# A change to a kernel

A Trainium2 kernel in Tile. Each change is traced through the code before it is run; then its result is given, and at the end why.

## The inputs

From the reference program:

~~~python
D_MODEL = 1024
BATCH = 1
SEQ = 256
DEPTH = 2
GRID_W = 64
CTX_LEN = 256
N_EVEN = (DEPTH + 1) // 2
N_ODD = DEPTH // 2
HEAD_DIM = 64
BLK = 128
A_HEADS = 4
A_DIM = 128
A_WIDTH = A_HEADS * A_DIM
A_CHUNK = 64
B_HEADS = 8
B_KV = 2
B_WIN = 128
C_HEADS = 8
C_KV = 2
D_HEADS = 8
NA_ROWS = 8
NA_COLS = 16
MIX_WIDTH = A_WIDTH + B_HEADS * HEAD_DIM
D_FF = 2816
ROPE_THETA = 10000.0
EPS = 1e-6
NEG = -1e30
EVEN_SPLITS = (A_WIDTH, A_WIDTH, A_WIDTH, A_WIDTH, 4 * A_HEADS, B_HEADS * HEAD_DIM, B_KV * HEAD_DIM, B_KV * HEAD_DIM)
ODD_SPLITS = (C_HEADS * HEAD_DIM, C_KV * HEAD_DIM, C_KV * HEAD_DIM, D_HEADS * HEAD_DIM, D_HEADS * HEAD_DIM, D_HEADS * HEAD_DIM)
EVEN_COLS = sum(EVEN_SPLITS)
ODD_COLS = sum(ODD_SPLITS)
f32 = jnp.float32
PLE_DIM = 256
BLOCK = 128
N_MIXERS = 3
LN_EPS = 1e-5
DEEPNORM_ALPHA = (2 * DEPTH) ** 0.25
DEEPNORM_BETA = (8 * DEPTH) ** -0.25
A_GROUPS = ((128, 1), (512, 4), (2048, 16))
A_HEADS_2 = D_MODEL // HEAD_DIM
B_KV_HEADS = 2
C_N_SEL = 16
def setup_inputs(seed=0):
    out = dict(first_inputs(seed))
    for name, value in second_inputs(seed + 1).items():
        if name != "x":
            out[name + "_2"] = value
    return out
def setup_inputs(seed=0):
    import zlib
    import numpy as np
    out = dict(_drawn_inputs(seed))
    spreads = {}
    factors = {'ada_b': 2.951,
     'norm_g': 8.0,
     'ffn_conv_b': 8.0,
     'mlstm_head_g': 8.0,
     'swa_qk_g': 8.0,
     'swa_sink': 8.0,
     'gqa_qk_g': 8.0,
     'na_qk_g': 8.0,
     'na_rpb': 8.0,
     'b_sinks_2': 8.0}
    for name, (base, spread) in spreads.items():
        noise = np.random.default_rng([zlib.crc32(name.encode()), seed]).standard_normal(out[name].shape)
        drawn = base * np.exp(spread * noise) if base else spread * noise
        out[name] = jnp.asarray(drawn.astype(out[name].dtype))
    for name, factor in factors.items():
        out[name] = (out[name] * factor).astype(out[name].dtype)
    return out
~~~

## The kernel

This version passes the check below. Parts that the changes do not touch are left out, as marked.

~~~python
from contextlib import ExitStack
import numpy as np
import concourse.bacc as _bacc
import concourse.bass as bass
import concourse.tile as _tile
from concourse import mybir
from concourse._compat import with_exitstack
F32 = mybir.dt.float32
F32R = mybir.dt.float32r
BF16 = mybir.dt.bfloat16
AF = mybir.ActivationFunctionType
ALU = mybir.AluOpType
# ... lines 13 to 30 left out
R_SWA = 0
R_GQA = 128
# ... lines 33 to 35 left out
R_N = 408
# ... lines 37 to 40 left out
T_AXC = 1280
T_AXS = 1408
# ... lines 43 to 58 left out
def _tables():
# ... lines 60 to 72 left out
    cs = np.cos(ang)
    sn = np.sin(ang) * sgn
    for b in range(2):
        t[:, T_AXC + 64 * b:T_AXC + 64 * b + 64] = cs[128 * b:128 * b + 128]
        t[:, T_AXS + 64 * b:T_AXS + 64 * b + 64] = sn[128 * b:128 * b + 128]
# ... lines 78 to 89 left out
    sn = np.concatenate([-np.sin(an), np.sin(an)], -1)
    for b in range(2):
        o = 64 * b
        t[:, T_NC + o:T_NC + o + 64] = cn[128 * b:128 * b + 128]
        t[:, T_NS + o:T_NS + o + 64] = sn[128 * b:128 * b + 128]
        t[:, T_PC + o:T_PC + o + 64] = cn[pm[128 * b:128 * b + 128]]
        t[:, T_PS + o:T_PS + o + 64] = sn[pm[128 * b:128 * b + 128]]
    c = 63 - i % 64
    st = np.clip(c - 8, 0, 48)
# ... lines 99 to 111 left out
def _plan():
    p = []
    def cols(name, c0, cn=256, k0=0, kn=8, kind="g"):
        p.append((kind, name, k0, kn, c0, cn))
    def ada(l, j, c):
        cols(("ada_w", l), 1024 * j + 256 * c, kind=("a", l, j, c))
    def adas(l, js):
        return [(l, j, c) for j in js for c in range(4)]
# ... lines 120 to 138 left out
    def spread(extra, start, tail=0):
        q = list(extra)
        body = p[start:]
        del p[start:]
        for x in body:
            p.append(x)
            if len(q) > tail:
                ada(*q.pop(0))
        while q:
            ada(*q.pop(0))
    e = ("even_w_in", 0)
    for c in range(4):
        ada(0, 1, c)
        ada(0, 0, c)
    n = len(p)
    for c0 in (2576, 2064, 2320, 512, 768, 0, 256, 1024, 1280):
        cols(e, c0)
    spread(adas(0, (2, 4)), n)
    n = len(p)
    wout(0, 1)
    cols(e, 1536)
    cols(e, 1792)
    wout(0, 0)
# ... lines 162 to 175 stand in the diff
        for g in range(3):
            for s in range(3):
                cols(a, 3072 * g + 1024 * s + 256 * hg)
        cols(a, 9216 + 256 * hg)
    for half in range(2):
        for n in range(2):
            cols(("a_w_out_2", 0), 512 * n, 512, 4 * half, 4)
    cols(("ple_w_proj_2", 0), 0, 1024, 0, 2)
    for n in range(4):
        cols(("ple_w_gate_2", 0), 256 * n)
    b = ("b_w_in_2", 0)
    cols(b, 1024)
    for hg in range(4):
        cols(b, 256 * hg)
        cols(b, 1280 + 256 * hg)
# ... lines 191 to 201 left out
class _K:
# ... lines 203 to 221 left out
    def nm(self, s):
        self.n += 1
        return f"{s}_{self.n}"
    def psum(self, tag, shape, bufs=None):
        kw = {} if bufs is None else {"bufs": bufs}
        n = int(np.prod(shape[1:]))
        t = self.ps.tile([128, 512], F32, tag=tag, name=self.nm(tag), **kw)
# ... lines 229 to 242 left out
    def e(self, *shape):
        n = int(np.prod(shape))
        v = self.tm.tile([128, 512], F32, tag="e", name=self.nm("e"))[:, 0:n]
# ... lines 246 to 252 left out
    def ptile(self, tag):
        return self.ap.tile([128, 512], F32, tag=tag, name=self.nm(tag))
    def small(self, shape, tag):
        return self.sm.tile(list(shape), F32, tag=tag, name=self.nm(tag))
    def wraw(self):
        t = self.raw_p.tile([128, 2048], F32, tag="raw", name=self.nm("raw"))
# ... lines 259 to 261 left out
    def split(self, raw, kn, cn):
# ... lines 263 to 265 left out
        hi = p.tile([128, 1024], F32R, tag="hi", name=self.nm("whi"))
        lo = p.tile([128, 1024], F32R, tag="lo", name=self.nm("wlo"))
        nc.scalar.copy(hi, raw)
        if self.pool_lo and self.ws % self.pool_lo == 0:
            nc.gpsimd.scalar_tensor_tensor(lo, raw, 1.0, hi.bitcast(F32), op0=ALU.mult, op1=ALU.subtract)
# ... lines 271 to 273 left out
    def prefetch(self, n):
        while len(self.ready) < n and self.wi < len(self.plan):
            kind, name, k0, kn, c0, cn = self.plan[self.wi]
            raw = self.wraw()
            if kind != "g":
                self.ready.append((kind, raw.rearrange("p (k c) -> p k c", k=kn)))
                continue
            W = []
            for x, (a, ka, b, cb) in enumerate(_subs(kn, cn)):
                W.append(self.split(raw[:, 1024 * x:1024 * x + 1024], ka, cb) + (a, ka, b, cb))
            self.ready.append((kind, W))
    def w(self):
        while True:
            self.prefetch(1)
            kind, W = self.ready.pop(0)
            self.prefetch(self.lookahead)
            if kind == "g":
                return W
            self.ada(kind, W)
    def flush_ada(self):
        while True:
# ... lines 295 to 297 left out
            kind, W = self.ready.pop(0)
            self.ada(kind, W)
    def mm_t(self, out, W, s, X, k0, first, last):
        nc = self.nc
        hi, lo, a, ka = W[0:4]
# ... lines 303 to 308 left out
    def gemm_t(self, W, X, n, evac, k0=0, parts=None, hooks=()):
        sl = lambda m: slice(128 * m, 128 * m + 128)
        parts = parts or [(0, n)]
        if W[0][2] != W[1][2]:
            ms = W[0][5] // 128
            accs = [self.pg(128, n) for _ in range(ms)]
            for i, (a, b) in enumerate(parts):
                Xp = [t[:, :, a:b] for t in X]
                for x in range(2):
                    for m in range(ms):
                        self.mm_t(accs[m][:, a:b], W[x], sl(m), Xp, k0, x == 0, x == 1)
                        if x and i == len(parts) - 1:
                            evac(m, accs[m])
        else:
            hooks = list(hooks)
            for i, (a, b) in enumerate(parts):
                Xp = [t[:, :, a:b] for t in X]
                for x in range(2):
                    for m in range(W[x][5] // 128):
                        acc = self.pg(128, n)
                        self.mm_t(acc[:, a:b], W[x], sl(m), Xp, k0, True, True)
                        if len(parts) > 1:
                            evac(W[x][4] // 128 + m, acc, a, b)
                        else:
                            evac(W[x][4] // 128 + m, acc)
# ... lines 334 to 337 left out
    def gemm_n(self, W, X, tb, out):
        nc = self.nc
        s = slice(tb * 128, tb * 128 + 128)
        for x in range(2):
            hi, lo, a, ka = W[x][0:4]
# ... lines 343 to 347 left out
    def constants(self):
# ... lines 349 to 360 left out
        nc.vector.tensor_scalar(th, th, 0.5, 0.5, op0=ALU.mult, op1=ALU.add)
# ... lines 362 to 368 left out
        self.mhalf = cst.tile([128, 8], F32, name="mhalf")
        nc.vector.memset(self.mhalf, -0.5)
        self.H = [cst.tile([128, KD, 512], F32R, name=f"H{i}") for i in range(2)]
        self.rows = cst.tile([128, R_N], F32, name="rows")
# ... lines 373 to 381 left out
    def ada(self, kind, raw):
        nc = self.nc
        _, l, j, c = kind
# ... lines 385 to 393 left out
        red = self.small([128, 2, 2], "adr")
        nc.vector.tensor_reduce(red, tp.rearrange("p q (g m) -> p q m g", g=4)[:, :, 0:2, :], axis=AX.X, op=ALU.add)
        o = self.mod[l][:, j, :, 2 * c:2 * c + 2].rearrange("p t q -> p q t")
        a0 = C_ADAB + 48 * l + 8 * j + 2 * c
        nc.vector.tensor_tensor(o, red, self.cols[:, a0:a0 + 2].unsqueeze(2).to_broadcast([128, 2, 2]), op=ALU.add)
        if j in (1, 4):
            g = C_NG + 16 * l + 8 * (j // 3) + 2 * c
            nc.vector.scalar_tensor_tensor(o, o, 1.0, self.cols[:, g:g + 2].unsqueeze(2).to_broadcast([128, 2, 2]),
                                           op0=ALU.add, op1=ALU.mult)
    def stat(self, n, tag="o"):
        return [self.psum(tag, (128, n), 1 if tag == "o" else 2), n, 0, None]
    def stat_add(self, st, src, square=True):
# ... lines 406 to 411 left out
        st[3] = sq
# ... lines 413 to 429 left out
    def stat_bcast(self, cs, nb):
        bc = self.pt(128, 128 * nb)
        for b in range(nb):
            self.nc.tensor.matmul(bc[:, 128 * b:128 * b + 128], cs[:, b:b + 1].to_broadcast([128, 128]), self.ident,
                                  start=True, stop=True)
        return bc
    def stat_rstd(self, st, eps):
        return self.stat_bcast(self.stat_pow(self.stat_col(st), eps, st[1] // 128), st[1] // 128)
    def stat_pow(self, col, eps, nb):
        nc = self.nc
        cs = self.small([128, nb], "ncol")
        nc.vector.tensor_scalar(cs, col, eps, None, op0=ALU.add)
        rs = self.small([128, nb], "nrs")
        nc.gpsimd.tensor_tensor(rs, cs, self.mhalf[:, 0:nb], op=ALU.pow)
        return rs
    def sumsq_bcast(self, src, n, eps, square=True, rstd=True):
        st = self.stat(n)
        for k in range(KD):
            self.stat_add(st, src(k), square)
        if rstd:
            return self.stat_rstd(st, eps)
        cs = self.small([128, n // 128], "ncol")
        self.nc.vector.tensor_copy(cs, self.stat_col(st))
        return self.stat_bcast(cs, n // 128)
    def stats(self, segs):
        return {t: self.stat(b - a, "s" if t else "o") for a, b, t in segs}
# ... lines 456 to 468 stand in the diff
        t0, t1 = segs[0][0], segs[-1][1]
        n = t1 - t0
        for k in ks:
            xr = self.e(n)
            nc.vector.tensor_mul(xr, self.xt[:, k, t0:t1], bc)
            fu = self.e(n)
            for a, b, t in segs:
                sl = slice(a - t0, b - t0)
                A = self.mod[l][:, 3 * w + 1, t, k:k + 1]
                B = self.mod[l][:, 3 * w, t, k:k + 1]
                nc.scalar.activation(H[0][:, k, h0 + a - t0:h0 + b - t0], xr[:, sl], AF.Identity, bias=B, scale=A)
                nc.gpsimd.tensor_scalar(fu[:, sl], xr[:, sl], A, B, op0=ALU.mult, op1=ALU.add)
            nc.vector.tensor_sub(H[1][:, k, h0:h0 + n], fu, H[0][:, k, h0:h0 + n].bitcast(F32))
    def hilo(self, hi, lo, src, scale=None):
        nc = self.nc
# ... lines 484 to 486 left out
        else:
            nc.scalar.activation(hi, src, AF.Copy if isinstance(scale, float) else AF.Identity, scale=scale)
            nc.vector.scalar_tensor_tensor(lo, src, scale, hi.bitcast(F32), op0=ALU.mult, op1=ALU.subtract)
# ... lines 490 to 493 left out
def _mlstm_gates(K, hp, pool, agw, H):
# ... lines 495 to 498 left out
    ws = [K.ptile("P") for _ in range(3)] + [K.ptile("PT") for _ in range(3)]
# ... lines 500 to 502 left out
    rst = [K.e(512) for _ in range(2)]
# ... lines 504 to 506 left out
    nc.vector.scalar_tensor_tensor(e1, f, -1.0, f, op0=ALU.mult, op1=ALU.max)
# ... lines 508 to 514 left out
    nc.vector.tensor_tensor_scan(F[a], rst[0][a], lf[a], 0.0, ALU.mult, ALU.add)
    nc.vector.tensor_tensor_scan(F[b, ::-1], rst[0][b, ::-1], lf[b, ::-1], 0.0, ALU.mult, ALU.add)
    nc.vector.tensor_sub(E, li, F)
    nc.vector.tensor_tensor_scan(ML[a], rst[1][a], E[a], NEG, ALU.add, ALU.max)
    nc.vector.tensor_tensor_scan(ML[b, ::-1], rst[1][b, ::-1], E[b, ::-1], NEG, ALU.add, ALU.max)
    C = hp.tile([36, 4], F32, name="Cc")
    nc.vector.memset(C, 0.0)
    order = ((0, 1, 2, 3), (1, 0, 3, 2))
    last = (lambda blk: 128 * blk + 127, lambda blk: 128 * blk)
    for d, r in ((0, a), (1, b)):
        o = order[d]
        for p in range(3):
            e = last[d](o[p])
            nc.vector.scalar_tensor_tensor(C[r, o[p + 1]:o[p + 1] + 1], ML[r, e:e + 1], C[r, o[p]:o[p] + 1],
                                           F[r, e:e + 1], op0=ALU.max, op1=ALU.add)
    v = lambda t: t.rearrange("p (b s) -> p b s", b=4)
    nc.vector.tensor_tensor(v(M), v(ML), C.unsqueeze(2).to_broadcast([36, 4, 128]), op=ALU.max)
# ... lines 532 to 535 left out
    for i in range(4):
        for j in range(i + 1, 4):
            pairs[i, j] = n
            for d, r in ((0, a), (1, b)):
                o = order[d]
                src = E[r, 128 * o[i]:128 * o[i] + 128] if j == i + 1 else EX[n - 1][r]
                e = last[d](o[j - 1])
                nc.vector.tensor_scalar(EX[n][r], src, F[r, e:e + 1], None, op0=ALU.add)
# ... lines 544 to 554 left out
    nc.vector.tensor_scalar(nid, idn, -1.0, None, op0=ALU.mult)
    return dict(M=M, cols=cols, pairs=pairs, order=order, nid=nid)
def _mlstm_head(K, pool, h, st, qT, kT, vN, tri):
    nc = K.nc
    W = {}
    PT = []
    offs = []
    ord_pos = [{blk: p for p, blk in enumerate(o)} for o in st["order"]]
    for d in range(2):
        r = h + 32 * d
        nm = K.pt(128, 512)
        nc.tensor.matmul(nm, st["nid"][:, r:r + 1].to_broadcast([36, 128]), st["M"], start=True, stop=True)
        md = K.e(512)
        nc.vector.tensor_tensor(md.rearrange("p (b s) -> p b s", b=4), nm.rearrange("p (b s) -> p b s", b=4),
                                tri[d].unsqueeze(1).to_broadcast([128, 4, 128]), op=ALU.add)
        pos = ord_pos[d]
        Wt = pool.tile([128, 1280], F32, tag="wt", name=K.nm("wt"), bufs=4)
        off = {}
        n = 0
        for i in range(4):
            for j in range(4):
# ... lines 576 to 579 left out
                src = md if i == j else nm
# ... lines 581 to 583 left out
        W[d] = Wt
        offs.append(off)
    for i in range(4):
        t0 = 0 if i < 2 else 256
        S = K.pscore(128, 512 - t0)
        nc.tensor.matmul(S, kT[:, h, 128 * i:128 * i + 128], qT[:, h, t0:512], start=True, stop=True)
        for d in range(2):
            js = [j for j in range(4) if (i, j) in offs[d]]
            runs = []
            for j in js:
                if runs and runs[-1][1] == j:
                    runs[-1][1] = j + 1
                else:
                    runs.append([j, j + 1])
            for j0, j1 in runs:
                o = offs[d][i, j0]
                w = W[d][:, o:o + 128 * (j1 - j0)]
                nc.vector.tensor_mul(w, S[:, 128 * j0 - t0:128 * j1 - t0], w)
    hn = pool.tile([128, 4, 128], F32, tag="hn", name=K.nm("hn"), bufs=2)
    ssq = K.small([128, 4], "hss")
    for j in range(4):
        o = K.pscore(128, 2, 129) if j % 2 else K.po(128, 2, 129)
        for d in range(2):
            iis = [i for i in range(4) if (i, j) in offs[d]]
            for x, i in enumerate(iis):
                f = offs[d][i, j]
                nc.tensor.matmul(o[:, d], W[d][:, f:f + 128], vN[:, i, h, :], start=(x == 0), stop=(x == len(iis) - 1))
        dn = K.small([128, 2], "dn")
        nc.vector.scalar_tensor_tensor(dn, o[:, :, 128], -1.0, st["cols"][:, 10 + j, h:h + 33:32], op0=ALU.mult,
                                       op1=ALU.max)
        nc.vector.tensor_tensor(dn, o[:, :, 128], dn, op=ALU.max)
        rc = K.small([128, 2], "drc")
        nc.vector.reciprocal(rc, dn)
        nc.scalar.activation(hn[:, j], o[:, 0, 0:128], AF.Identity, scale=rc[:, 0:1])
        nc.vector.scalar_tensor_tensor(hn[:, j], o[:, 1, 0:128], rc[:, 1:2], hn[:, j], op0=ALU.mult, op1=ALU.add)
        junk = pool.tile([128, 128], F32, tag="junk", name=K.nm("junk"), bufs=2)
        nc.scalar.activation(junk, hn[:, j], AF.Square, accum_out=ssq[:, j:j + 1])
    ms = K.small([128, 4], "hms")
    nc.vector.tensor_scalar(ms, ssq, 1.0 / 128.0, EPS, op0=ALU.mult, op1=ALU.add)
    rs = K.small([128, 4], "hrs")
    nc.gpsimd.tensor_tensor(rs, ms, K.mhalf[:, 0:4], op=ALU.pow)
    nc.vector.tensor_mul(hn, hn, rs.unsqueeze(2).to_broadcast([128, 4, 128]))
# ... lines 626 to 636 left out
def _score(K, out, q, k, stop=True):
    K.nc.tensor.matmul(out, q[0], k[0], start=True, stop=False)
    K.nc.tensor.matmul(out, q[1], k[1], start=False, stop=stop)
def _rms8(K, ps, n, mul=None):
# ... lines 641 to 643 left out
    ss = K.small([128, n], "qss")
    nc.vector.tensor_reduce(ss, sq, axis=AX.X, op=ALU.add)
    ms = K.small([128, n], "qms")
    if mul == "eighth":
        nc.vector.tensor_scalar(ms, ss, 64.0 * EPS, None, op0=ALU.add)
    else:
        nc.vector.tensor_scalar(ms, ss, 1.0 / 64.0, EPS, op0=ALU.mult, op1=ALU.add)
    return ms
def _pow(K, out, ms, n):
    K.nc.gpsimd.tensor_tensor(out, ms, K.mhalf[:, 0:n], op=ALU.pow)
# ... lines 654 to 658 left out
def _gain_tables(K, pool, g, cs, sn, name):
# ... lines 660 to 665 left out
    nc.vector.tensor_mul(C, cs, g.unsqueeze(1).to_broadcast([128, 2, 64]))
    nc.vector.tensor_mul(S, sn, gs.unsqueeze(1).to_broadcast([128, 2, 64]))
    return C, S
def _attn_pair(K, pr, nk, q, k, vv, ocol, scale=None, nscale=None, nsink=None, sink=None, masks=None, bias=None,
# ... lines 670 to 672 left out
    nb = K.small([128, 2], "nb")
    l = K.small([128, 2], "ls")
    rc = K.small([128, 2], "rc")
# ... lines 676 to 679 left out
    else:
        s2 = None
        S = [K.pscore(128, nk) for _ in range(2)]
# ... lines 683 to 692 left out
    if s2 is not None:
        nc.vector.tensor_reduce(nb, s2, axis=AX.X, op=ALU.max, negate=neg)
    else:
        for e in range(2):
            nc.vector.tensor_reduce(nb[:, e:e + 1], S[e], axis=AX.X, op=ALU.max, negate=neg)
    if scale is not None:
        nc.vector.tensor_mul(nb, nb, nscale)
    if nsink is not None:
        nc.vector.tensor_tensor(nb, nb, nsink, op=ALU.min)
    P = [K.ptile("P")[:, 0:nk] for _ in range(2)]
    for e in range(2):
        sc = 1.0 if scale is None else scale[:, e:e + 1]
        nc.scalar.activation(P[e], S[e], AF.Exp, bias=nb[:, e:e + 1], scale=sc, accum_out=l[:, e:e + 1])
    if nsink is not None:
        es = K.small([128, 2], "es")
        nc.vector.tensor_add(es, nb, sink)
# ... lines 709 to 713 left out
def _normalise(K, P, rc):
    nc = K.nc
    nc.vector.tensor_scalar(P[0], P[0], rc[:, 0:1], None, op0=ALU.mult)
    nc.gpsimd.tensor_scalar(P[1], P[1], rc[:, 1:2], 0.0, op0=ALU.mult, op1=ALU.add)
def _pv(K, P, kb, vv, ocol, ident):
# ... lines 719 to 727 left out
    else:
        PT = []
        for e in range(2):
            PT.append(K.ptile("PT")[:, 0:128 * kb].rearrange("p (b q) -> p b q", b=kb))
# ... lines 732 to 741 left out
def _layer0(K):
    nc, tc = K.nc, K.tc
    cols, rows = K.cols, K.rows
    segs = ((0, 256, 1), (256, 512, 0))
    with tc.tile_pool(name="h0", bufs=1) as hp, ExitStack() as es:
        H = K.H
        with tc.tile_pool(name="raw0", bufs=8) as rp:
# ... lines 749 to 757 left out
            nc.scalar.copy(bc, K.rstd(segs))
            K.lookahead = 0
            agw = K.split(agw, 8, 128)
            for c in range(5):
                if c < 4:
                    for _ in range(2):
                        K.ada(*K.ready.pop(0))
                if c:
                    K.modulate(0, 0, segs, H, bc, 0, (2 * c - 2, 2 * c - 1))
            K.lookahead = 1
            K.prefetch(1)
            nc.sync.dma_start(rows, K.aps["rows"].partition_broadcast(128))
        pool = es.enter_context(tc.tile_pool(name="l0", bufs=1))
        if K.stop == "h0":
            K.dump("h0", H[0].bitcast(F32)), K.dump("h0l", H[1].bitcast(F32))
            return
        kT = pool.tile([128, 4, 512], F32, name="kT")
        qT = pool.tile([128, 4, 512], F32, name="qT")
        mixb = [pool.tile([128, 4, 512], F32R, name=f"mixb{i}") for i in range(2)]
        with tc.tile_pool(name="att0", bufs=3) as ap, tc.tile_pool(name="swa", bufs=1) as sp:
            K.ap = ap
# ... lines 779 to 785 stand in the diff
            nc.gpsimd.tensor_copy(idb, K.ident)
            nsink = sp.tile([128, 8], F32, name="nsink")
            nc.vector.tensor_scalar(nsink, rows[:, R_SINK:R_SINK + 8], -1.0, None, op0=ALU.mult)
            for pr in range(4):
                o = K.po(128, 4, 128)
                kvh = pr // 2
                h2 = slice(2 * pr, 2 * pr + 2)
                for t in range(4):
                    nk = 256 if t < 2 else 512
                    masks = None if t < 2 else (((384, swm[0]),) if t == 2 else ((256, swm[1]),))
                    _attn_pair(K, pr, nk,
                               lambda e: [q["T"][e][:, pr, 128 * t:128 * t + 128]] * 2,
                               lambda e: [x[:, kvh, 0:nk] for x in kv["kT"]],
                               lambda e, b: kv["v"][:, b, 64 * kvh:64 * kvh + 64], o[:, t],
                               q["r"][:, t, h2], q["nr"][:, t, h2], nsink[:, h2],
                               rows[:, R_SINK + 2 * pr:R_SINK + 2 * pr + 2], masks, idm=idb)
                K.hilo(mixb[0][:, pr], mixb[1][:, pr], o.rearrange("p t q -> p (t q)"))
        for T, s in ((kT, 128.0 ** -0.5), (qT, 1.0)):
            for c in range(2):
                K.gemm_t(K.w(), H, 512, lambda m, g: nc.scalar.activation(T[:, 2 * c + m], g, AF.Copy, scale=s))
        with tc.tile_pool(name="mls", bufs=1) as mp:
            vN = mp.tile([128, 4, 4, 129], F32, name="vN")
            nc.gpsimd.memset(vN[:, :, :, 128:129], 1.0)
            for c in range(2):
                W = K.w()
                for t in range(2):
                    g = K.pg(128, 2, 256)
                    for b in range(2):
                        K.gemm_n(W, H, 2 * t + b, g[:, b])
# ... lines 815 to 818 left out
            for h in range(4):
                _mlstm_head(K, mp, h, st, qT, kT, vN, tri)
            hg2 = mp.tile([128, 4], F32, name="hg2")
            nc.vector.tensor_scalar(hg2, cols[:, C_HG:C_HG + 4], 0.5, None, op0=ALU.mult)
            _wout(K, 0, mixb, segs)
            def gate(h, g):
                ta = K.e(512)
                nc.scalar.activation(ta, g, AF.Tanh, scale=0.5)
                nc.vector.scalar_tensor_tensor(qT[:, h], ta, 1.0, qT[:, h], op0=ALU.add, op1=ALU.mult)
# ... lines 828 to 835 left out
            st = K.stats(segs)
            _wout(K, 0, mixa, segs, 0, ((256, 512), (0, 256)), st, K.norm(st[0], 0, 1, segs[1], 256))
# ... lines 838 to 841 left out
    return _ffn(K, 0, segs, st, K.stats)
# ... lines 843 to 852 left out
def _wout(K, l, mix, segs, k0=0, parts=None, st=None, hooks=()):
    nc = K.nc
    t0 = segs[0][0]
    def evac(m, g, lo=0, hi=512):
        for a, b, t in segs:
            if a - t0 < lo or b - t0 > hi:
                continue
            x = K.xt[:, m, a:b]
            nc.vector.scalar_tensor_tensor(x, g[:, a - t0:b - t0], K.mod[l][:, 2, t, m:m + 1], x, op0=ALU.mult,
                                           op1=ALU.add)
            if st:
                K.stat_add(st[t], x)
    for c in range(2):
        K.gemm_t(K.w(), mix, segs[-1][1] - t0, lambda m, g, *r: evac(4 * c + m, g, *r), k0, parts if c else None,
                 hooks if c else ())
def _ffn(K, l, segs, st, nxt=None):
    nc, tc, cols = K.nc, K.tc, K.cols
    t0, n = segs[0][0], segs[-1][1] - segs[0][0]
    ns = n // 256
    with tc.tile_pool(name=f"f{l}", bufs=1) as pool, tc.tile_pool(name=f"fw{l}", bufs=3) as wx:
        H = [h[:, :, t0:t0 + n] for h in K.H]
        split = len(segs) > 1
        for h in K.norm(st[segs[0][2]], l, 1, segs[0], t0):
# ... lines 876 to 879 left out
        nc.vector.tensor_scalar(hw[:, 0:3], cw[:, :, 22:44], 0.5, None, op0=ALU.mult)
        nc.vector.tensor_scalar(hw[:, 3], cb[:, 22:44], 0.5, None, op0=ALU.mult)
        def conv(g, w0, w1, w2, b):
# ... lines 883 to 886 left out
            nc.vector.scalar_tensor_tensor(yv[:, :, 1:], gv[:, :, :-1], w0, yv[:, :, 1:], op0=ALU.mult, op1=ALU.add)
            nc.vector.scalar_tensor_tensor(yv[:, :, :-1], gv[:, :, 1:], w2, yv[:, :, :-1], op0=ALU.mult, op1=ALU.add)
            return y
        parts = {}
        K.wx = wx
        def glu(f, Gh, Gl, fi, gate, val):
            th = K.e(n)
            nc.scalar.activation(th, gate, AF.Tanh, scale=0.5)
            nc.vector.scalar_tensor_tensor(gate, th, 1.0, gate, op0=ALU.add, op1=ALU.mult)
            nc.vector.tensor_mul(val, gate, val)
            K.hilo(Gh[:, fi], Gl[:, fi], val)
        def up(i):
            f0, fn = FPARTS[i]
            G = pool.tile([128, 2, 4, n], F32R, tag="G", name=K.nm("G"), bufs=2)
# ... lines 901 to 908 left out
                    val = conv(g, hw[:, 0, f:f + 1], hw[:, 1, f:f + 1], hw[:, 2, f:f + 1], hw[:, 3, f:f + 1])
                    glu(f, G[:, 0], G[:, 1], 2 * s + m, gates[m], val)
                first = ((256, 512), (0, 256)) if split and i == 0 and s == 0 else None
                K.gemm_t(K.w(), H, n, eg, 0, first)
                K.gemm_t(K.w(), H, n, ev)
        def down(i, st=None):
            fn = FPARTS[i][1]
            def evac(m, g, lo=0, hi=512):
                for a, b, t in segs:
                    if a - t0 < lo or b - t0 > hi:
                        continue
                    x = K.xt[:, m, a:b]
                    nc.vector.scalar_tensor_tensor(x, g[:, a - t0:b - t0], K.mod[l][:, 5, t, m:m + 1], x,
                                                   op0=ALU.mult, op1=ALU.add)
                    if st:
                        K.stat_add(st[t], x)
# ... lines 925 to 931 stand in the diff
                down(i - 1)
        K.lookahead = 0
        nst = nxt(segs) if nxt else None
        down(len(FPARTS) - 1, nst)
        K.lookahead = 1
        K.wx = None
# ... lines 938 to 950 stand in the diff
        nc.scalar.copy(v[:, 2 * t:2 * t + 2], ps[:, :, 128:256])
        kr = K.e(2, 2, 64)
        pk = ps[:, :, 0:128].rearrange("p b (h d) -> p b h d", h=2)
        nc.scalar.copy(kr, pk)
        k4 = kr.rearrange("p b h d -> p (b h) d")
        ms = _rms8(K, k4, 4)
        _pow(K, rk[:, t], ms, 4)
        rb = rk[:, t].unsqueeze(2).to_broadcast([128, 4, 64])
        nc.vector.tensor_mul(k4, k4, rb)
        out = K.e(2, 2, 2, 64)
        if t == 0:
            for x in range(2):
                nc.vector.tensor_mul(out[:, :, :, x], kr, g.unsqueeze(1).unsqueeze(1).to_broadcast([128, 2, 2, 64]))
        else:
            sw = K.e(2, 2, 64)
            vv = lambda t_: t_.rearrange("p b h (g x f) -> p (b h g) x f", x=2, f=16)
            nc.vector.tensor_copy(vv(sw)[:, :, ::-1, :], vv(kr))
            nc.vector.tensor_mul(kr, kr, C.unsqueeze(2).to_broadcast([128, 2, 2, 64]))
            nc.vector.tensor_mul(sw, sw, S.unsqueeze(2).to_broadcast([128, 2, 2, 64]))
            for x in range(2):
                nc.vector.tensor_add(out[:, :, :, x], kr, sw)
        tp = K.pt(128, 2, 2, 128)
        for b in range(2):
            for h in range(2):
                nc.tensor.transpose(tp[:, h, b], out[:, b, h].rearrange("p x d -> p (x d)"), K.ident)
        sl = slice(256 * t, 256 * t + 256)
        K.hilo(kT[0][:, :, sl], kT[1][:, :, sl], tp.rearrange("p h b q -> p h (b q)"))
    return dict(kT=kT, v=v)
def _q_gqa(K, pool, H, g, cs, sn, tbs):
    nc = K.nc
    C, S = _gain_tables(K, pool, g, cs, sn, K.nm("qg"))
    r = pool.tile([128, 4, 8], F32, name=K.nm("qr"))
    nr = pool.tile([128, 4, 8], F32, name=K.nm("qnr"))
    nt = 128 * (tbs[-1] + 2 - tbs[0])
    T = [pool.tile([128, 4, nt], F32R, name=K.nm("qT2")) for _ in range(2)]
    for c in range(2):
        W = K.w()
        for t0 in tbs:
            ps = K.pg(128, 2, 256)
            for b in range(2):
                K.gemm_n(W, H, t0 + b, ps[:, b])
            p8 = ps.rearrange("p b (h d) -> p (b h) d", d=64)
# ... lines 993 to 1003 stand in the diff
                nc.vector.tensor_mul(q.rearrange("p b (h d) -> p (b h) d", d=64), p8,
                                     g.unsqueeze(1).to_broadcast([128, 8, 64]))
            else:
                sw = _swap(K, ps.rearrange("p b c -> p (b c)"), 8, 16)
                s4 = sw.rearrange("p (b h d) -> p b h d", b=2, d=64)
                bc = lambda t_: t_.unsqueeze(2).to_broadcast([128, 2, 4, 64])
                nc.vector.tensor_mul(q4, p4, bc(C))
                nc.vector.tensor_mul(s4, s4, bc(S))
                nc.vector.tensor_add(q4, q4, s4)
            tp = K.pt(128, 2, 2, 128)
            for b in range(2):
                for x in range(2):
                    nc.tensor.transpose(tp[:, x, b], q[:, b, 128 * x:128 * x + 128], K.ident)
            o = 128 * (t0 - tbs[0])
            _stack_q(K, [x[:, 2 * c:2 * c + 2, o:o + 256] for x in T], tp.rearrange("p x b q -> p x (b q)"))
    return dict(T=T, r=r, nr=nr)
def _layer1(K, st):
    nc, tc, rows = K.nc, K.tc, K.rows
    segs = ((0, 256, 1), (256, 512, 0))
    lat = ((256, 512, 0),)
    with tc.tile_pool(name="l1", bufs=1) as pool, \
            tc.tile_pool(name="att1", bufs=3) as ap:
        K.ap = ap
        H = K.H
        for h in K.norm(st[1], 1, 0, segs[0], 0):
            h()
        axc = K.table(T_AXC, 128, pool, "axc1").rearrange("p (b d) -> p b d", b=2)
        axs = K.table(T_AXS, 128, pool, "axs1").rearrange("p (b d) -> p b d", b=2)
        J = K.table(T_J, 128, pool, "J")
# ... lines 1033 to 1048 stand in the diff
            o = K.po(128, 2, 128)
            kvh = pr // 2
            h2 = slice(2 * pr, 2 * pr + 2)
            for t in range(2):
                _attn_pair(K, pr, 512,
                           lambda e: [q["T"][e][:, pr, 128 * t:128 * t + 128]] * 2,
                           lambda e: [x[:, kvh] for x in kv["kT"]],
                           lambda e, b: kv["v"][:, b, 64 * kvh:64 * kvh + 64], o[:, t],
                           q["r"][:, 2 + t, h2], q["nr"][:, 2 + t, h2])
            K.hilo(mix[0][:, pr], mix[1][:, pr], o.rearrange("p t q -> p (t q)"))
        kg = pool.tile([128, 64], F32, name="nkg")
        nc.vector.tensor_mul(kg, rows[:, R_NA:R_NA + 64], rows[:, R_NA + 64:R_NA + 128])
        kT = [pool.tile([128, 4, 512], F32R, name=f"nkT{i}") for i in range(2)]
        qT = [pool.tile([128, 8, 256], F32R, name=f"nqT{i}") for i in range(2)]
        for kind in range(3):
            for c in range(2):
                W = K.w()
                for t in ((0, 1) if kind < 2 else (1,)):
                    ps = K.pg(128, 2, 256)
                    for b in range(2):
                        K.gemm_n(W, H, 2 * t + b, ps[:, b])
# ... lines 1070 to 1075 left out
                    ms = _rms8(K, p8, 8, "eighth" if kind == 2 else None)
                    rr = K.small([128, 8], "rr")
                    _pow(K, rr, ms, 8)
                    if kind == 0:
                        x = K.e(2, 256)
                        x8 = x.rearrange("p b (h d) -> p (b h) d", d=64)
                        nc.vector.tensor_mul(x8, p8, rr.unsqueeze(2).to_broadcast([128, 8, 64]))
                        nc.vector.tensor_mul(x8, x8, kg.unsqueeze(1).to_broadcast([128, 8, 64]))
                        tp = K.pt(128, 2, 2, 128)
                        for b in range(2):
                            for y in range(2):
                                nc.tensor.transpose(tp[:, y, b], x[:, b, 128 * y:128 * y + 128], K.ident)
                        _stack_q(K, [y[:, 2 * c:2 * c + 2, 256 * t:256 * t + 256] for y in kT],
                                 tp.rearrange("p x b q -> p x (b q)"))
                        continue
                    r4 = rr.rearrange("p (b h) -> p b h", b=2)
                    def wr(o, hs):
                        for z in range(2):
                            nc.vector.tensor_tensor(o[:, :, :, z], p4[:, :, hs],
# ... lines 1095 to 1103 stand in the diff
                           lambda e: [x[:, 2 * pr + e, 128 * t:128 * t + 128] for x in qT],
                           lambda e: [kT[e][:, pr]] * 2,
                           lambda e, b: K.xt[:, 2 * b + pr // 2, 128 * (pr % 2) + 64 * e:128 * (pr % 2) + 64 * e + 64],
                           o[:, 0], bias=lambda e: (256, nb[t][:, 2 * pr + e].rearrange("p k c -> p (k c)")),
                           ident=J)
                sl = slice(128 - 128 * t, 256 - 128 * t)
                K.hilo(mix[0][:, 4 + pr, sl], mix[1][:, 4 + pr, sl], o[:, 0])
        if K.stop == "mix1":
            K.dump("mix1", mix[0].bitcast(F32)), K.dump("mix1l", mix[1].bitcast(F32))
            return
        _wout(K, 1, mix, lat)
        st = K.stats(lat)
        _wout(K, 1, mix, lat, 4, None, st)
        K.flush_ada()
    _ffn(K, 1, lat, st)
def _stack_k(K, dst, write, perm=None):
# ... lines 1120 to 1129 left out
def _ln_gate(K, i, y, x1, X1, pool, dst):
# ... lines 1131 to 1135 left out
    for k in range(KD):
# ... lines 1137 to 1140 left out
        nc.gpsimd.tensor_scalar(x1[:, k], y[:, k], g, b, op0=ALU.mult, op1=ALU.add)
        nc.vector.tensor_sub(X1[1][:, k], x1[:, k], X1[0][:, k].bitcast(F32))
    pp = _ple_proj(K, pool, i)
    def evac(m, g):
        th = K.e(256)
        nc.scalar.activation(th, g, AF.Tanh, scale=0.5)
        nc.vector.scalar_tensor_tensor(th, th, 1.0, pp[:, m], op0=ALU.add, op1=ALU.mult)
# ... lines 1148 to 1150 left out
def _rope2(K, ps, C, S, parts=False):
# ... lines 1152 to 1156 left out
    bc = lambda t_: t_.unsqueeze(2).to_broadcast([128, 2, 4, 64])
# ... lines 1158 to 1163 left out
def _tables2(K, pool, oc, os_, scale, name):
    nc = K.nc
    r = []
    for o, n in ((oc, "c"), (os_, "s")):
        t = K.table(o, 128, pool, name + n, bufs=1)
        q = pool.tile([128, 128], F32, name=name + n + "q", bufs=1)
        nc.vector.tensor_scalar(q, t, scale, None, op0=ALU.mult)
        r.append((q.rearrange("p (b d) -> p b d", b=2), t.rearrange("p (b d) -> p b d", b=2)))
# ... lines 1172 to 1179 left out
def _silu2(K, W, H, dst):
    nc = K.nc
    def evac(m, g):
        th = K.e(256)
        nc.scalar.activation(th, g, AF.Tanh, scale=0.5)
        nc.vector.scalar_tensor_tensor(dst[:, m], th, 1.0, g, op0=ALU.add, op1=ALU.mult)
    K.gemm_t(W, H, 256, evac)
# ... lines 1187 to 1190 left out
def _wout2(K, mix, x, y):
    nc = K.nc
    def evac(half, m, g):
        if half == 0:
            nc.vector.scalar_tensor_tensor(y[:, m], x[:, m], ALPHA, g, op0=ALU.mult, op1=ALU.add)
# ... lines 1196 to 1200 left out
def _block2a(K):
    nc, tc = K.nc, K.tc
    with tc.tile_pool(name="a2", bufs=1) as pool, tc.tile_pool(name="aw", bufs=2) as wx, ExitStack() as es:
        K.wx = wx
        qp = es.enter_context(tc.tile_pool(name="a2q", bufs=2))
        K.ap = es.enter_context(tc.tile_pool(name="att2", bufs=3))
        xp = pool.tile([128, KD, 256], F32, name="xp")
        H = [h[:, :, 0:256] for h in K.H]
        for k in range(KD):
            src = K.xt[:, k, 256:512].rearrange("p (c b a) -> p a b c", a=4, b=4)
            nc.gpsimd.tensor_scalar(xp[:, k].rearrange("p (a b c) -> p a b c", a=4, b=4), src, 1.0, 0.0,
                                    op0=ALU.mult, op1=ALU.add)
# ... lines 1213 to 1217 left out
        def gemms(hg):
            qT = [qp.tile([128, 2, 256], F32, tag=f"qTa{i}", name=K.nm("qTa"), bufs=1) for i in range(2)]
            kT = [qp.tile([128, 2, 256], F32, tag=f"kTa{i}", name=K.nm("kTa"), bufs=1) for i in range(2)]
            qS = [qp.tile([128, 2, 256], F32R, tag=f"qS{i}", name=K.nm("qS")) for i in range(2)]
            kS = [qp.tile([128, 4, 256], F32R, tag=f"kS{i}", name=K.nm("kS")) for i in range(2)]
            v = [qp.tile([128, 2, 256], F32, tag=f"va{i}", name=K.nm("va"), bufs=1 if i else 2) for i in range(3)]
            for g in range(3):
                for s in range(3):
                    W = K.w()
                    ps = K.pg(128, 2, 256)
                    for b in range(2):
                        K.gemm_n(W, H, b, ps[:, b])
                    if s == 2:
                        nc.scalar.activation(v[g], ps, AF.Copy, scale=0.5)
                    else:
                        q, q2 = _rope2(K, ps, cq if s == 0 else ck, sq if s == 0 else sk, g == 0 and s == 1)
                        if g:
                            _tpose4(K, (qT if s == 0 else kT)[g - 1], q)
                        elif s:
                            def wr(o, hs):
                                for z in range(2):
                                    nc.vector.tensor_add(o[:, :, :, z], q[:, :, hs], q2[:, :, hs])
# ... lines 1240 to 1248 left out
            return qT, kT, qS, kS, v
        def attn(hg, qT, kT, qS, kS, v):
            for pr in range(2):
                o = K.po(128, 2, 128)
                for t in range(2):
                    P = [K.ptile("P") for _ in range(2)]
                    nb = K.small([128, 2], "nb")
                    l = K.small([128, 2], "ls")
                    rc = K.small([128, 2], "rc")
                    for e in range(2):
# ... lines 1259 to 1262 left out
                        for g in range(2):
                            nc.tensor.matmul(S[:, 256 + 128 * g:384 + 128 * g], qT[g][r, pr, ts], kT[g][r, pr, ts],
                                             start=True, stop=True)
                        Sm = K.e(512)
                        nc.vector.tensor_tensor_reduce(Sm, S, mk[:, t], 1.0, 3e38, ALU.add, ALU.min, nb[:, e:e + 1])
                        nc.scalar.activation(P[e], Sm, AF.Exp, bias=nb[:, e:e + 1], scale=-1.0,
# ... lines 1269 to 1274 left out
                kt = 2 * hg + pr
                _gated(K, o.rearrange("p t q -> p (t q)"), zs[:, kt], mx[0][:, kt], mx[1][:, kt])
# ... lines 1277 to 1283 left out
        K.wx = None
        pool2 = es.enter_context(tc.tile_pool(name="a2b", bufs=1))
        _wout2(K, mx, xp, y)
        _ln_gate(K, 0, y, xp, H, pool2,
                 lambda m, a, b: nc.vector.tensor_tensor(
                     K.xt[:, m, 256:512].rearrange("p (c b a) -> p a b c", a=4, b=4),
                     a.rearrange("p (a b c) -> p a b c", a=4, b=4),
                     b.rearrange("p (a b c) -> p a b c", a=4, b=4), op=ALU.add))
    K.dump("x2a", K.xt)
def _block2b(K):
    nc, tc, rows = K.nc, K.tc, K.rows
    with tc.tile_pool(name="b2", bufs=1) as pool, tc.tile_pool(name="b2q", bufs=2) as qp, \
            tc.tile_pool(name="att3", bufs=4) as ap, tc.tile_pool(name="bw", bufs=2) as wx:
        K.ap = ap
        K.wx = wx
        H = [h[:, :, 256:512] for h in K.H]
# ... lines 1300 to 1308 left out
        nc.vector.tensor_scalar(nsink, rows[:, R_BSINK:R_BSINK + 16], -1.0, None, op0=ALU.mult)
        zs = pool.tile([128, KD, 256], F32, name="zsb")
        mx = [h[:, :, 0:256] for h in K.H]
        W = K.w()
        ps = K.pg(128, 2, 256)
        for b in range(2):
            K.gemm_n(W, H, b, ps[:, b])
# ... lines 1316 to 1322 left out
        bc = lambda t_: t_.unsqueeze(2).to_broadcast([128, 2, 2, 64])
# ... lines 1324 to 1328 left out
        kT = [pool.tile([128, 2, 256], F32R, name=f"kTb{i}") for i in range(2)]
# ... lines 1330 to 1333 left out
        K.hilo(kT[0], kT[1], tp.rearrange("p h b q -> p h (b q)"))
        def gemms(hg):
            ps = K.pg(128, 2, 256)
            W = K.w()
            for b in range(2):
                K.gemm_n(W, H, b, ps[:, b])
            q, _ = _rope2(K, ps, cq, sq)
            qT = [qp.tile([128, 2, 256], F32R, tag=f"qTb{i}", name=K.nm("qTb")) for i in range(2)]
# ... lines 1342 to 1348 left out
        def attn(hg, qT):
            for pr in range(2):
                o = K.po(128, 2, 128)
                kt = 2 * hg + pr
                kvh = kt // 4
                h2 = slice(2 * kt, 2 * kt + 2)
                for t in range(2):
                    nk = 128 + 128 * t
                    _attn_pair(K, pr, nk,
                               lambda e: [qT[e][:, pr, 128 * t:128 * t + 128]] * 2,
                               lambda e: [x[:, kvh, 0:nk] for x in kT],
                               lambda e, b: v[:, b, 64 * kvh:64 * kvh + 64], o[:, t],
                               nsink=nsink[:, h2], sink=rows[:, R_BSINK + 2 * kt:R_BSINK + 2 * kt + 2],
                               masks=((0, m0),) if t == 0 else ((0, m1),), idm=idb)
                _gated(K, o.rearrange("p t q -> p (t q)"), zs[:, kt], mx[0][:, kt], mx[1][:, kt])
# ... lines 1364 to 1377 left out
def kernel_body(ctx: ExitStack, tc: _tile.TileContext, aps, out, stop=None, dbg=None):
    K = _K(ctx, tc, aps, out, stop, dbg)
    K.constants()
    st = None
    for name, f in (("l0", _layer0), ("l1", lambda K: _layer1(K, st)), ("a", _block2a), ("b", _block2b)):
        r = f(K)
        st = r if name == "l0" else None
        if stop in (name, "h0", "mix0", "xm0", "mix1") and (stop == name or stop[-1] == name[-1]):
# ... lines 1386 to 1388 left out
def _layout(i):
    i = {k: np.asarray(v) for k, v in i.items()}
    out = {}
    kt = lambda a: np.ascontiguousarray(a.reshape(-1, 128, a.shape[-1]).transpose(1, 0, 2))
    x = np.concatenate([i["ctx"][0], i["x"][0]], 0)
    out["xt"] = kt(np.ascontiguousarray(x.T))
    out["ct"] = kt(np.stack([i["c"][0], i["c_ctx"]], -1))
# ... lines 1396 to 1402 left out
    out["agw"] = kt(agw)
# ... lines 1404 to 1406 left out
    out["rows"] = np.concatenate([i[n].reshape(-1) for n in ("swa_qk_g", "gqa_qk_g", "na_qk_g", "swa_sink",
# ... lines 1408 to 1411 left out
    out["p"] = np.stack([kt(np.ascontiguousarray(p[l].T)) for l in range(2)])
# ... lines 1413 to 1435 left out
~~~

## The check

Each version is built for the chip and then run in the instruction-level simulator with its race detector on. The run must end, and the outputs must be finite and agree with the reference within bounds. A version can fail by a data race, a semaphore race, a deadlock, NaN or inf, wrong values, a read of memory that it has not written, or a refusal by the build. The simulator fills memory that was never written with NaN and refuses most reads of bytes that still belong to an earlier tile. Tile gives a tile its slot at its first write; tiles of one tag take their slots in the order in which the code first writes them, while other ready work may be reordered; a deadlock over slots is found when the kernel is built.

## Change 1, to the kernel above

~~~diff
--- before.py
+++ after.py
@@ -162,14 +162,15 @@
     spread(adas(0, (3,)) + adas(0, (5,)), n, 2)
     n = len(p)
     ffn(0)
-    spread(adas(1, (1, 0, 2, 4, 3)), n, 2)
+    late = adas(1, (2, 4, 3, 5))
+    spread(adas(1, (1, 0)) + late[:12], n, 1)
     o = ("odd_w_in", 0)
+    n = len(p)
     for c0 in (512, 0, 256, 1280, 1536, 1792, 2048, 768, 1024):
         cols(o, c0)
-    n = len(p)
     wout(1, 0)
     wout(1, 1)
-    spread(adas(1, (5,)), n, 2)
+    spread(late[12:], n, 2)
     ffn(1)
     a = ("a_w_in_2", 0)
     for hg in range(4):
@@ -456,13 +457,13 @@
     def rstd(self, segs):
         t0, t1 = segs[0][0], segs[-1][1]
         return self.sumsq_bcast(lambda k: self.xt[:, k, t0:t1], t1 - t0, EPS)
-    def norm(self, st, l, w, seg, h0):
+    def norm(self, st, l, w, seg, h0, pad=0):
         v = {}
         nb = st[1] // 128
         return [lambda: self.stat_flush(st),
                 lambda: v.update(c=self.stat_col(st)),
                 lambda: v.update(r=self.stat_pow(v["c"], EPS, nb)),
-                lambda: v.update(b=self.stat_bcast(v["r"], nb)),
+                lambda: v.update(b=self.stat_bcast(v["r"], nb))] + [lambda: None] * pad + [
                 lambda: self.modulate(l, w, (seg,), self.H, v["b"], h0)]
     def modulate(self, l, w, segs, H, bc, h0=0, ks=range(KD)):
         nc = self.nc
@@ -779,7 +780,7 @@
             st = _mlstm_gates(K, hp, pool, agw, H)
             axc = K.table(T_AXC, 128, sp, "axc").rearrange("p (b d) -> p b d", b=2)
             axs = K.table(T_AXS, 128, sp, "axs").rearrange("p (b d) -> p b d", b=2)
-            kv = _kv_gqa(K, sp, K.w(), H, rows[:, R_SWA + 64:R_SWA + 128], axc, axs, 4)
+            kv = _kv_gqa(K, sp, K.w(), H, rows[:, R_SWA + 64:R_SWA + 128], axc, axs, (0, 1))
             q = _q_gqa(K, sp, H, rows[:, R_SWA:R_SWA + 64], axc, axs, (0, 2))
             swm = [K.table(o, 128, sp, n, BF16) for o, n in ((T_SW1, "sw1"), (T_SW2, "sw2"))]
             idb = hp.tile([128, 128], BF16, name="idb")
@@ -925,7 +926,7 @@
             cuts = ((256, 512), (0, 256)) if split and fn < 4 else None
             for c in range(2 if fn == 4 else 1):
                 K.gemm_t(K.w(), parts[i], n, lambda m, g, *r: evac(4 * c + m, g, *r), 0, cuts,
-                         K.norm(st[0], l + 1, 0, segs[1], 256) if st else ())
+                         K.norm(st[0], l + 1, 0, segs[1], 256, 3) if st else ())
         for i in range(len(FPARTS)):
             up(i)
             if i:
@@ -938,13 +939,14 @@
         K.flush_ada()
     K.dump(f"x{l}", K.xt)
     return nst
-def _kv_gqa(K, pool, W, H, g, cs, sn, ntb):
+def _kv_gqa(K, pool, W, H, g, cs, sn, order):
     nc = K.nc
     C, S = _gain_tables(K, pool, g, cs, sn, K.nm("kg"))
     v = pool.tile([128, 4, 128], F32, name=K.nm("v"))
-    kT = [pool.tile([128, 2, 512], F32R, name=K.nm("kT2")) for _ in range(2)]
+    kt = pool.tile([128, 2048], F32R, tag="kT2", name=K.nm("kT2"))
+    kT = [kt[:, 1024 * i:1024 * i + 1024].rearrange("p (h k) -> p h k", h=2) for i in range(2)]
     rk = pool.tile([128, 2, 4], F32, name=K.nm("rk"))
-    for t in range(2):
+    for t in order:
         ps = K.pg(128, 2, 256)
         for b in range(2):
             K.gemm_n(W, H, 2 * t + b, ps[:, b])
@@ -993,11 +995,10 @@
             p4 = ps.rearrange("p b (h d) -> p b h d", d=64)
             ms = _rms8(K, p8, 8, "eighth")
             hs = slice(4 * c, 4 * c + 4)
-            rr = K.small([128, 8], "rr")
-            _pow(K, rr, ms, 8)
-            rv = rr.rearrange("p (b h) -> p b h", b=2)
-            nc.vector.tensor_copy(r[:, t0:t0 + 2, hs], rv)
-            nc.vector.tensor_scalar(nr[:, t0:t0 + 2, hs], rv, -1.0, None, op0=ALU.mult)
+            rv = r[:, t0:t0 + 2, hs]
+            nc.gpsimd.tensor_tensor(rv, ms.rearrange("p (b h) -> p b h", b=2), K.mhalf.rearrange("p (b h) -> p b h", b=2),
+                                    op=ALU.pow)
+            nc.gpsimd.tensor_scalar(nr[:, t0:t0 + 2, hs], rv, -1.0, 0.0, op0=ALU.mult, op1=ALU.add)
             q = K.e(2, 256)
             q4 = q.rearrange("p b (h d) -> p b h d", d=64)
             if t0 == 0:
@@ -1033,16 +1034,18 @@
         nam = K.table(T_NAM, 64, pool, "nam")
         rp = K.aps["rpb"]
         def load_bias(t):
-            nb = pool.tile([128, 8, 4, 64], F32, tag="nab", name=K.nm("nab"))
+            nb = pool.tile([128, 2048], F32R, tag="nab" if t == 0 else "kT2", name=K.nm("nab")).bitcast(F32)
+            nb = nb.rearrange("p (h k c) -> p h k c", h=8, k=4)
             for r in range(2):
                 for kr in range(4):
                     src = bass.AP(rp.tensor, rp.offset + (2 * t + r + kr + 4) * 31 - 48, [[1, 64], [465, 8], [1, 64]])
                     nc.sync.dma_start(nb[64 * r:64 * r + 64, :, kr], src)
-            v = nb.rearrange("p h k c -> p (h k) c")
-            nc.gpsimd.tensor_tensor(v, v, nam.unsqueeze(1).to_broadcast([128, 32, 64]), op=ALU.add)
+            for h in range(0, 8, 2):
+                v = nb[:, h:h + 2].rearrange("p h k c -> p (h k) c")
+                nc.gpsimd.tensor_tensor(v, v, nam.unsqueeze(1).to_broadcast([128, 8, 64]), op=ALU.add)
             return nb
         nb = [load_bias(0)]
-        kv = _kv_gqa(K, pool, K.w(), H, rows[:, R_GQA + 64:R_GQA + 128], axc, axs, 4)
+        kv = _kv_gqa(K, pool, K.w(), H, rows[:, R_GQA + 64:R_GQA + 128], axc, axs, (1, 0))
         q = _q_gqa(K, pool, H, rows[:, R_GQA:R_GQA + 64], axc, axs, (2,))
         mix = [pool.tile([128, KD, 256], F32R, name=f"mix1{i}") for i in range(2)]
         for pr in range(4):
@@ -1095,9 +1098,8 @@
                                                     r4[:, :, hs].unsqueeze(3).to_broadcast([128, 2, 2, 64]),
                                                     op=ALU.mult)
                     _stack_k(K, [y[:, 4 * c:4 * c + 4] for y in qT], wr, J)
+        nb.append(load_bias(1))
         for t in range(2):
-            if t:
-                nb.append(load_bias(1))
             for pr in range(4):
                 o = K.po(128, 1, 128)
                 _attn_pair(K, pr, 512,
~~~

### Trace

1. Hunks in order.
- `_plan`: layer 1's ada chunks are regrouped as `late`, with new `start` and `tail` values for `spread`.
- `norm`: `pad` no-op hooks go before `modulate`, which holds the PSUM tile `v["b"]` longer.
- `_layer0`: the call passes order `(0, 1)`.
- `down`: pad 3.
- `_kv_gqa`: one F32R tile `[128, 2048]` of tag `kT2` replaces two, and the loop follows `order`.
- `_q_gqa`: the power goes straight into `r`, and `nr` is made on gpsimd; tag `rr` is dropped there.
- `load_bias`: F32R tile viewed as F32; tag `nab` for t=0 and `kT2` for t=1; four adds replace one.
- `_layer1`: order `(1, 0)`, and `load_bias(1)` moves ahead of the loop over t.

2. Plan, first `spread`. `late = adas(1, (2, 4, 3, 5))` has 16 items, and `late[:12]` is j = 2, 4, 3. The extra list is 8 + 12 = 20, in the old order 1, 0, 2, 4, 3. The layer-0 FFN body is counted from `up` and `down`. D_FF/128 = 22 tiles, taken two at a time with two gemms each, give 22 chunks. The `down` calls take two chunks for each 4-tile part and one for the 2-tile part. If the parts are five of 4 and one of 2, that gives 11, so 33 in all. With tail 1, 19 adas follow the first 19 chunks and one follows the last chunk. Old: 18 and 2. Is j = 1, 0 complete before `modulate(1, 0, ...)` in the last `down`? They follow body chunks 1 to 8, so yes. The tail ada is j=3, c=3, taken by `K.flush_ada()` in `_ffn`; its use is in layer 1's `_ffn` norm. Closed.

3. Plan, second `spread`. `n` is now taken before the nine `cols(o, c0)`, so the body is 9 + 4 = 13 chunks. Each `_wout` takes two, by `for c in range(2)`. `late[12:]` holds four chunks of j=5. With tail 2 the list becomes 512, ada, 0, ada, 256, ..., wout, ada, ada. The g-chunk order is unchanged: kv takes 512 and q takes 0 and 256. `w()` loops past ada items: `if kind == "g": return W`, otherwise `self.ada(kind, W)`. The two adas therefore run inside the two `w()` calls of `_q_gqa`, between gemms, before that trip's `K.pg` is taken. The last two are taken by `K.flush_ada()` ahead of `_ffn(K, 1, ...)`, whose `down` is the first reader of `K.mod[l][:, 5, ...]`. The raw tile of a waiting ada is held while one more chunk is prefetched, as in the old mixed lists. Lines 385 to 393 of `ada` are left out; they are unaltered.

4. `norm` with pad 3. The list is four hooks, then `[lambda: None] * 3`, then `modulate`: 8 hooks. The brackets balance: `v.update(b=self.stat_bcast(v["r"], nb))]` closes the first list. Where are hooks run? Lines 334 to 337 of `gemm_t` are left out. A bound comes from `_wout` with c=1: its `4 * c + m` gives 4 evacuations per part, and it passes 5 hooks, of which the fifth writes H. Those five are all needed, so one hook per evacuation cannot be the whole scheme; leftovers must be run too. In the last `down` (fn=2, chunk 1024 wide, halves 512 wide) a part has 2 × 4 = 8 evacuations, so 8 hooks fit even at one each.

5. Can `v["b"]` lose its slot while the no-ops pass? It comes from `K.pt`. Between hook 4 and hook 8 the printed code takes `K.pg` accumulators and calls `K.stat_add(st[t], x)`, which adds into `st[1]`. No `K.w()` runs inside `gemm_t`, so no ada can come in, and no other `K.pt` is written in the printed lines. Even with one slot, the next `K.pt` user follows `modulate` in program order. `modulate` writes H columns 256 to 511, while that gemm reads `parts[i]`; all `up` reads of H come earlier. The delay closes as harmless.

6. Order `(1, 0)` in `_kv_gqa`. Trip t=1 reads H columns 256 to 511, written by the hooks of step 4; trip t=0 reads 0 to 255, written by `for h in K.norm(st[1], 1, 0, segs[0], 0): h()` just above. Both precede the call. `v[:, 2*t:2*t+2]`, `rk[:, t]` and `sl = slice(256 * t, 256 * t + 256)` are indexed by t, so the outputs land at the same places. Nothing is carried from one trip to the next.

7. `kt` views. Half i is `kt[:, 1024*i:1024*i+1024]`, viewed as h=2, k=512. `K.hilo(kT[0][:, :, sl], ...)` writes [128, 2, 256] in F32R, and readers `x[:, kvh, 0:nk]` and `x[:, kvh]` have kvh 0 or 1. Two trips fill 512 columns of both halves. Size is 2048 × 4 = 8 KiB, equal to the two former 4 KiB tiles.

8. `_q_gqa`. `rv = r[:, t0:t0+2, hs]` is [128, 2, 4]; `ms` [128, 8] and `mhalf` [128, 8] are viewed as b=2, h=4, so shapes agree. All operands are in SBUF, as gpsimd needs. Old `rv` flattened b then h in the same way. The next gpsimd instruction reads `rv`. The Trainium skill (GPSIMD Engine Reference) warns that consecutive Pool instructions are no barrier between cores, but the partitions read are the ones each core wrote, and Tile tracks this read after write through the tile `r`. `rv * -1 + 0` equals the old value. Is `rr` still read below? The rest of the loop uses `p8`, `g`, `C`, `S` and `q`; `rr` is absent. For layer 1, `tbs=(2,)` writes r[:, 2:4], and attention reads `q["r"][:, 2 + t, h2]`: covered.

9. `load_bias`. The tile is viewed through `.bitcast(F32)` and then as [128, 8, 4, 64]: 8 × 4 × 64 = 2048. The DMA target `nb[64*r:64*r+64, :, kr]` is [64, 8, 64], matching `[[1, 64], [465, 8], [1, 64]]`, with F32 on the destination, so no cast on the sync queue if rpb is F32 as before. The adds for h = 0, 2, 4, 6 take [128, 8, 64] each against `nam` broadcast to the same shape: all 8 heads, each once. The attention bias still receives an F32 view, so a matmul or add on it sees the former dtype.

10. Slot of `kT2`, with one buffer in the pool. First writer is `_kv_gqa`'s `hilo`. Its last readers are the score matmuls in `_attn_pair` of the four-pair GQA loop. `nb.append(load_bias(1))` stands after that loop and the three-kind loop, so every old reader precedes the new first write. Does anything read `kv["kT"]` afterwards? The neighbourhood attention uses the local `kT` named `nkT0/1`, and its V comes from `K.xt`. So the release does not depend on the new tile, and no cycle forms. The gpsimd adds wait for DMAs that wait for TensorE work issued earlier.

11. Could `nb[0]` be overwritten now that both biases live together? It is tag `nab` and the other is `kT2`: separate slots. `nb[t]` finds index 1, because the append is before the loop. In the old code the second load waited for the first's readers; that wait is no longer needed. Space is 8 + 8 KiB, as before.

12. Weighing. The riskiest new access is the DMA of `load_bias(1)` into the slot of the GQA keys; the position of the append after the last `x[:, kvh] for x in kv["kT"]` closes it. The hidden hook lines leave a small doubt over pad 3, narrowed by the 5-hook call in `_wout`. No fault was found; the forecast is a pass.

Verdict before the run: it passes the check (chance of passing: 90 in 100).

### Result

The version passed the check.

## Why change 1 passed

A near version read memory that it had not written, or went out of bounds:

~~~text
RuntimeError: Attempt to read data for sbuf tensor mod1_97 (id: 19) accessed memory that's uninitialized
~~~

From that version to this one (the hunks that bear on the fault; 4 others are left out):

~~~diff
--- before.py
+++ after.py
@@ -163,5 +163,6 @@
     n = len(p)
     ffn(0)
-    spread(adas(1, (1, 0)), n, 2)
+    late = adas(1, (2, 4, 3, 5))
+    spread(adas(1, (1, 0)) + late[:12], n, 1)
     o = ("odd_w_in", 0)
     n = len(p)
@@ -170,5 +171,5 @@
     wout(1, 0)
     wout(1, 1)
-    spread(adas(1, (2, 4, 3, 5)), n, 4)
+    spread(late[12:], n, 2)
     ffn(1)
     a = ("a_w_in_2", 0)
~~~

The weak place is the order of the `ada` chunks that fill `mod[1]`. `spread` puts one after each body chunk only while `len(q) > tail`; whatever remains goes after the last body chunk. The hooks of `norm(st[0], l + 1, 0, segs[1], 256, 3)` run `modulate` inside the last `down`, before `_ffn` reaches `K.flush_ada()`. That `modulate` reads `self.mod[l][:, 3 * w + 1, ...]` and `self.mod[l][:, 3 * w, ...]`, that is j=1 and j=0 of layer 1.

In the near version `spread(adas(1, (1, 0)), n, 2)` had 8 items: six followed body chunks 1 to 6, and j=0 with c=2 and c=3 were held past the last chunk. Each c fills `2 * c:2 * c + 2`, so columns 4 to 7 of the shift were unwritten. The message names `mod1_97`; the likely reader is the `bias=B` activation at k=4.

Here `adas(1, (1, 0)) + late[:12]` has 20 items with tail 1. All eight j=1 and j=0 items follow body chunks 1 to 8; the held one is j=3, c=3, read only by layer 1's `_ffn`. The other four items, `late[12:]`, are j=5: two run inside the `w()` calls of `_q_gqa` and two in `K.flush_ada()`, all before that `_ffn`. The deciding rule, producer before reader in program order, comes from the code; the message, which reports an unwritten read of `mod1_97`, agrees with it.

On a chip. No chip run of this version is shown, and a pass in the simulator leaves that open.

The trace in hindsight. Step 2 decided it: it places j=1 and j=0 after chunks 1 to 8 and identifies j=3, c=3 as the held item. Recounting gives 20 items, 19 placed early and one at the end. Step 3's 13 chunks and step 7's 8 KiB also hold.

Step 2's 33 chunks assume the unprinted `FPARTS` and `ffn` plan; steps 4 and 5 infer how left-out lines of `gemm_t` run hooks. The pass shows that no fault came of them in this build and simulation; it does not confirm the count or the hook scheme. Step 12 calls the `kT2` reuse riskiest, while the near run failed in the schedule that step 2 had closed.

To carry over. When a list of producers is shortened or reordered under a helper that holds back its last `tail` items, work out which items are held and whether a reader, here a hook inside the last gemm, runs before the flush.
